# A change to a kernel

A Trainium2 kernel in raw Bass. Each change is traced through the code before it is run; then its result is given, and at the end why.

## The inputs

From the reference program:

~~~python
D_MODEL = 1024
BATCH = 1
SEQ = 256
DEPTH = 1
GRID_W = 64
CTX_LEN = 256
RET_HEADS = 8
RET_QK_DIM = 128
RET_V_DIM = 256
RET_QK = RET_HEADS * RET_QK_DIM
RET_V = RET_HEADS * RET_V_DIM
RET_CHUNK = 128
ROPE_BASE = 10000.0
CONV_DIM = D_MODEL
CONV_WIDTH = 31
N_BRANCHES = 2
N_GROUPS = 4
EXPERTS_PER_GROUP = 8
N_EXPERTS = N_GROUPS * EXPERTS_PER_GROUP
EXPERT_TOP_K = 2
EXPERT_FF = 512
LN_EPS = 1e-5
ALPHA = (2.0 * DEPTH) ** 0.25
BETA = (8.0 * DEPTH) ** -0.25
Q_OFF = 0
K_OFF = Q_OFF + RET_QK
V_OFF = K_OFF + RET_QK
G_OFF = V_OFF + RET_V
GLU_OFF = G_OFF + RET_V
GATE_OFF = GLU_OFF + 2 * CONV_DIM
IN_COLS = GATE_OFF + N_BRANCHES * D_MODEL
DEPTH_2 = 2
N_MIXERS = 2
RMS_EPS = 1e-6
GMLP_EXPAND = 2
GMLP_WIDTH = GMLP_EXPAND * D_MODEL
GMLP_CHUNK = 128
GMLP_GROUPS = 8
GMLP_GROUP_WIDTH = GMLP_WIDTH // GMLP_GROUPS
HEAD_DIM = 64
HEADS_PER_GROUP = D_MODEL // HEAD_DIM
DILATED_GROUPS = ((128, 1), (512, 4), (2048, 16))
N_DIL_GROUPS = len(DILATED_GROUPS)
def setup_inputs(seed=0):
    out = dict(first_inputs(seed))
    for name, value in second_inputs(seed + 1).items():
        if name != "x":
            out[name + "_2"] = value
    return out
def setup_inputs(seed=0):
    import zlib
    import numpy as np
    out = dict(_drawn_inputs(seed))
    spreads = {}
    factors = {'b_ada': 5.249,
     'b_in': 8.0,
     'conv_dw_b': 8.0,
     'conv_ln_g': 26.051,
     'conv_ln_b': 49.476,
     'b_conv_out': 32.61,
     'b_mix_out': 21.913,
     'b_router_grp': 22.998,
     'b_router_exp': 28.041,
     'a_ln_b_2': 5.443,
     'ret_decay_fwd': 3.601,
     'ret_decay_bwd': 3.572,
     'ln1_b': 2.957,
     'ln2_b': 3.235}
    for name, (base, spread) in spreads.items():
        noise = np.random.default_rng([zlib.crc32(name.encode()), seed]).standard_normal(out[name].shape)
        drawn = base * np.exp(spread * noise) if base else spread * noise
        out[name] = __import__('jax').numpy.asarray(drawn.astype(out[name].dtype))
    for name, factor in factors.items():
        out[name] = (out[name] * factor).astype(out[name].dtype)
    return out
~~~

## The kernel

This version passes the check below. Parts that the changes do not touch are left out, as marked.

~~~python
from contextlib import ExitStack
import numpy as np
import concourse.bass as bass
from concourse import mybir
F32 = mybir.dt.float32
F32R = mybir.dt.float32r
BF16 = mybir.dt.bfloat16
ALU = mybir.AluOpType
ACT = mybir.ActivationFunctionType
AX_X = mybir.AxisListType.X
P = 128
T = 256
NT = T // P
D = 1024
KC = D // P
W = 512
HALF_K = 512
UC = HALF_K // P
H = 8
DK = 128
DV = 256
TAPS = 31
# ... lines 23 to 34 left out
RING = 6
ARENA = 53200 - RING * UC * W
FLAG_AT = 16512
RING_AT = FLAG_AT + 32
ARENA_AT = RING_AT + 4 * RING * UC * W
# ... lines 40 to 80 left out
def build(nc, a, out):
    with ExitStack() as ctx:
        sems = {}
        def S(name):
            if name not in sems:
                sems[name] = ctx.enter_context(nc.semaphore(name))
            return sems[name]
        arena = nc.alloc_sbuf_tensor_at("arena", [P, ARENA], F32, offset=ARENA_AT)
        at = [0]
        def carve(*shape, on=None):
            n = int(np.prod(shape))
            o = at[0] if on is None else on
            if on is None:
                at[0] += n
                assert at[0] <= ARENA, at[0]
            v = arena[:, o:o + n]
            if len(shape) == 2:
                v = v.rearrange("p (a b) -> p a b", a=shape[0])
            if len(shape) == 3:
                v = v.rearrange("p (a b c) -> p a b c", a=shape[0], b=shape[1])
            if len(shape) == 4:
                v = v.rearrange("p (a b c d) -> p a b c d", a=shape[0], b=shape[1], c=shape[2])
            return v, o
        def single_pass(name, *shape, on=None):
            return nc.alloc_sbuf_tensor_at(name, [P] + list(shape), F32R, offset=RING_AT if on is None else ARENA_AT + 4 * on)
        ring = nc.alloc_sbuf_tensor_at("ring", [P, RING, UC, W], F32, offset=RING_AT)
        aux, _ = carve(AUXN, W)
        x, o_x = carve(NT, D)
        XT, o_XT = carve(16, T)
        XT2, o_XT2 = carve(8, T)
        _, o_ml = carve(2048)
        z_pad, o_zp = carve(KC, T + 2 * PAD)
        tmp, o_tmp = carve(6, W)
        qT, o_qT = carve(H, T)
        kT, o_kT = carve(H, T)
        v_lat, o_v = carve(NT, H * DV)
        k_ctx, o_kc = carve(NT, D)
# ... lines 118 to 121 left out
        conv, _ = carve(KC, T, on=o_ml)
        cz, _ = carve(NT, D, on=o_zp)
        z_tok, _ = carve(2, NT, W, on=o_S + 2048)
        roped, _ = carve(2, NT, W, on=o_XT2)
        o_lo, _ = carve(NT, 4 * DV, on=o_kc)
        o_hi, _ = carve(NT, 4 * DV, on=o_XT2)
        sg, _ = carve(NT, H * DV, on=o_vc)
        gates, _ = carve(NT, 2048, on=o_v)
        mod_tail, _ = carve(3072, on=o_S)
        gate_f, _ = carve(D, on=o_kT + D)
        uT, _ = carve(16, T, on=o_v)
        x_ctx, _ = carve(NT, D, on=o_vc)
        rows16 = arena[0:32, o_tmp:o_tmp + P]
        bias_raw, _ = carve(W, on=o_tmp + 2048)
        bias_cols, _ = carve(36, on=o_tmp + 512)
        b_cols, _ = carve(2 * KC, on=o_tmp + 560)
# ... lines 138 to 179 left out
        flag = nc.alloc_sbuf_tensor_at("flag", [1, 1], mybir.dt.int32, offset=FLAG_AT)
        ps = ctx.enter_context(nc.psum_tensor("ps", [P, 8, W], F32))
        def pair(p):
            return ps[:, 2 * p:2 * p + 2, :]
# ... lines 184 to 189 left out
        def stream(name, w, cols, nk):
            first[name] = len(units)
            for t, c in enumerate(cols):
# ... lines 193 to 290 left out
        for tt in range(NT):
# ... lines 292 to 321 left out
        for tt in range(NT):
# ... lines 323 to 358 left out
        free0 = o_XT2 + 2048
        b_qT, _ = carve(2, KC, T, on=o_XT)
        b_kT, _ = carve(2, KC, T, on=free0)
        b_v, _ = carve(NT, D, on=free0 + 4096)
        b_acc, _ = carve(DIL, NT, HEADS, HD, on=free0 + 6144)
        b_z, _ = carve(NT, D, on=free0 + 12288)
        b_p, _ = carve(4, 384, on=free0 + 14336)
        b_pT, _ = carve(2, 4, 384, on=free0 + 15872)
        b_t2, _ = carve(NT, W, on=free0 + 18944)
        b_rope, _ = carve(2, NT, W, on=free0 + 19968)
        b_nm, _ = carve(DIL, NT, HEADS, on=o_sm)
        b_s, _ = carve(DIL, NT, HEADS, on=o_sm + 96)
        b_e, _ = carve(DIL, NT, HEADS, on=o_sm + 192)
        b_q, _ = carve(NT, HEADS, on=o_sm + 288)
        a_v, _ = carve(NT, 2048, on=free0)
        a_u, _ = carve(NT, 2048, on=free0 + 4096)
        a_z, _ = carve(NT, 2048, on=free0 + 8192)
        a_ws, _ = carve(KC, P, on=free0 + 12288)
        a_wsT, _ = carve(KC, P, on=free0 + 13312)
        a_tri, _ = carve(P, on=free0 + 14336)
        a_bs, _ = carve(KC, on=free0 + 14336 + P)
        a_bsr = arena[0:KC, free0 + 14600:free0 + 14600 + P]
        y2, _ = carve(NT, D, on=free0 + 6144)
        xt2_hi = single_pass("xt2_hi", KC, T, on=o_XT2)
        xt2_lo = single_pass("xt2_lo", KC, T, on=free0 + 22016)
        yt_hi = single_pass("yt_hi", 16, T, on=o_XT)
        yt_lo = single_pass("yt_lo", 16, T, on=free0)
        ot_hi = single_pass("ot_hi", KC, T, on=o_XT)
        ot_lo = single_pass("ot_lo", KC, T, on=o_XT + KC * T)
        w_hi2 = [single_pass("w_hi2_%d" % i, UC, W, on=(RING2 + i - RING) * UC * W) for i in range(2)]
        w_hi2.append(single_pass("w_hi2_2", UC, W, on=free0 + 24064))
        w_hi_ahead = [single_pass("w_hi_ahead%d" % i, UC, W, on=on) for i, on in enumerate((o_kc, o_vc))]
        ln2_g, _ = carve(D, on=o_XT + 2048)
        ln2_b, _ = carve(D, on=o_XT + 3072)
        pre0, _ = carve(D, on=o_XT2)
        gain0, _ = carve(D, on=o_bias - 512)
        bias0, _ = carve(D, on=o_cn)
        x_pre1, _ = carve(NT, D, on=o_kc)
        gain1, _ = carve(2, W, on=o_vc)
        h1, _ = carve(NT, D, on=o_vc + 2048)
        squares, _ = carve(4, NT)
        row_scale, _ = carve(2, NT)
        w_lo2 = single_pass("w_lo2", RING2, UC, W)
        ut_lo = [single_pass("ut_lo_lat", KC, T, on=o_x), single_pass("ut_lo_ctx", KC, T, on=o_cn)]
        bias_parts = single_pass("bias_parts", W, on=o_bias)
        bias_lead = single_pass("bias_lead", W, on=o_tmp + 2560)
        hot = single_pass("hot", 32, on=o_la)
        rt_lo = single_pass("rt_lo", 16, T, on=o_qT)
        cv_lo = single_pass("cv_lo", KC, T, on=o_tmp)
        o_log = o_cn + 2 * NT * T
        s_cols = [carve(KC, 2, 16, on=o_kT)[0], carve(KC, 2, 16, on=o_log)[0]]
# ... lines 410 to 416 stand in the diff
        weighted, _ = carve(T, on=free0 + 5700)
        hT, _ = carve(FF // P, SLOTS, on=free0 + 7424)
        gate_act, _ = carve(FF // P, SLOTS, on=free0 + 7936)
        gate_up_out, _ = carve(FF, on=free0 + 8192)
        ye_hi = single_pass("ye_hi", W, on=free0 + 9216)
        ye_lo = single_pass("ye_lo", W, on=free0 + 9728)
        ye, _ = carve(W, on=free0 + 9216)
        extra = [carve(UC, W, on=on)[0] for on in (o_S + 2048, o_S, o_XT2, o_XT + 2048)]
# ... lines 425 to 433 stand in the diff
        before_b = nc.alloc_sbuf_tensor_at("before_b", [P, P], BF16, offset=ARENA_AT + 4 * (free0 + 5960))
        hits_b = nc.alloc_sbuf_tensor_at("hits_b", [P, NT, NE], BF16, offset=ARENA_AT + 4 * (free0 + 6032))
        ones_b = nc.alloc_sbuf_tensor_at("ones_b", [P, P], BF16, offset=ARENA_AT + 4 * (free0 + 4736))
        spare, _ = carve(2)
        iota, _ = carve(T, on=free0 + 4352)
        before, _ = carve(P, on=free0 + 4608)
        slot_of, _ = carve(NT, NE, on=free0 + 4928)
        most, _ = carve(2, on=free0 + 4992)
        flag_f = arena[0:1, free0 + 5000:free0 + 5001]
        comb, _ = carve(NT, NE, on=free0 + 6144)
        rt, o_rt = carve(1024, on=free0 + 6300)
        h_tok, _ = carve(NT, D, on=free0 + 8192)
        assert free0 + 8192 + 2048 <= o_v + 4096
        norm_eps = [LN_EPS] * (H // 2) + [LN_EPS, LN_EPS, LN_EPS, RMS_EPS, LN_EPS, RMS_EPS, RMS_EPS, RMS_EPS]
        def suffix(rd):
            return "_b" if rd else ""
        def done_base(rd):
            return PER_ROUND * (rd - 1) if rd else n_before
        def full_of(s_, rd):
            return S("w_full%d%s" % (s_, suffix(rd) if s_ < RING2 else ""))
        def filled_times(s_, rd):
            return NE // 2 * (rd - 1) if rd and s_ < RING2 else fills_before[s_] + NE // 2 * rd
        def weights(odd, k, second=False):
            if second and not odd and k < EXTRA:
                return extra[k]
            s_ = expert_slot(odd, k)
            return ring[:, s_] if s_ < RING else homes[s_ - RING]
        MOE_NORM = H // 2 + 2
        block = ctx.enter_context(nc.Block())
        @block.sync
        def _(sp):
# ... lines 465 to 469 left out
            sp.dma_start(rows16[16:32], a["b_ada"][0:1, 0:2 * D].rearrange("o (k p) -> (o k) p", p=P)).then_inc(S("load_rows"), 16)
# ... lines 471 to 478 left out
            for part in range(2):
                for name, b in (("in", a["b_in"]), ("tail", a["b_ada"][0:1, 2 * D:6 * D]), ("conv", a["b_conv_out"]), ("mix", a["b_mix_out"])):
                    r = 32 * part + BIAS_ROWS[name]
# ... lines 482 to 511 left out
                ahead = [at_unit["tail", 1, 0], at_unit["tail", 1, 1], at_unit["tail", 2, 0]]
                if n in ahead:
                    sp.wait_ge(S("retT_turned"), 4)
                    expert_unit(0, 1, ahead.index(n), 0)
                if n == at_unit["tail", 6, 0]:
                    sp.wait_ge(S("merged"), 2)
                    for k in (4, 5):
                        expert_unit(0, 1, k, 0)
                if n == n_before - 1:
                    sp.wait_ge(S("unit_done"), end_of("conv", 1))
                    sp.wait_ge(S("mT_turned"), 2)
                    sp.dma_start(iota, a["c_iota"]).then_inc(S("load_slots"), 16)
                    sp.dma_start(before, a["c_before"]).then_inc(S("load_slots"), 16)
                if n == 3:
                    sp.dma_start(x, a["x"][0].rearrange("(t p) c -> p t c", p=P)).then_inc(S("load_x"), 16)
                if n == 5:
                    sp.dma_start(x_ctx, a["ctx"][0].rearrange("(t p) c -> p t c", p=P)).then_inc(S("load_ctx"), 16)
                if n == at_unit["glu", 1, 0]:
                    for name, v in zip(names[0:2], views[0:2]):
                        sp.dma_start(v, a[name]).then_inc(S("load_rope"), 16)
                    sp.dma_start(wr[:, :, 0:NG], a["w_router_grp"][0].rearrange("(p k) g -> p k g", p=P)).then_inc(S("load_router"), 16)
                    sp.dma_start(wr[:, :, NG:36], a["w_router_exp"][0].rearrange("(p k) g -> p k g", p=P)).then_inc(S("load_router"), 16)
                    sp.dma_start(br[:, 0:NG], a["b_router_grp"].broadcast_to([P, NG])).then_inc(S("load_router"), 16)
                    sp.dma_start(br[:, NG:36], a["b_router_exp"].broadcast_to([P, NE])).then_inc(S("load_router"), 16)
            def next_pair(e, rd):
                for odd in range(2):
                    for k in range(6):
                        sp.wait_ge(S("unit_done" + suffix(rd)), e * 6 + (done_base(rd) - 12 + 6 * odd + k + 1))
                        expert_unit(e, odd, k, rd)
            def second_pair():
                sp.wait_ge(S("h_ready"), NT)
                for k in range(2):
# ... lines 544 to 550 stand in the diff
                    expert_unit(4 if k < EXTRA else 2, 0, k, 0)
                for k in range(6):
                    sp.wait_ge(S("unit_done"), n_before + 6 + k + 1)
                    expert_unit(2, 1, k, 0)
            def third_pair():
                for odd in range(2):
                    for k in range(0 if odd else EXTRA, 6):
                        sp.wait_ge(S("unit_done"), n_before + 12 + 6 * odd + k + 1)
                        expert_unit(4, odd, k, 0)
            def first_pair():
                sp.wait_ge(S("unit_done"), end_of("mix", 1))
                for k in range(2):
                    expert_unit(0, 0, k, 0)
                expert_unit(0, 1, 3, 0)
                for k in range(2, 6):
                    sp.wait_ge(S("unit_done"), max(n for n in range(n_before) if slots_of[n] == expert_slot(0, k)) + 1)
                    expert_unit(0, 0, k, 0)
            def stream_round(rd):
                if rd == 0:
                    first_pair()
                else:
                    if rd == 1:
                        sp.wait_ge(S("unit_done"), n_before + n_moe)
                    else:
                        sp.wait_ge(S("unit_done_b"), done_base(rd))
                    for odd in range(2):
                        for k in range(6):
                            expert_unit(0, odd, k, rd)
                if rd:
                    next_pair(2, rd)
                    next_pair(4, rd)
                else:
                    second_pair()
                    third_pair()
                    for v, name in ((ln2_g, "ln2_g"), (ln2_b, "ln2_b"), (pre0, "norm_pre_2")):
                        sp.dma_start(v, a[name][0:1].broadcast_to([P, D])).then_inc(S("load_gains"), 16)
# ... lines 587 to 622 left out
        def _(pe):
# ... lines 624 to 631 left out
            def gemm_unit(name, t, j, hi, lo, nk=2, bias=None, at=0, half=None):
# ... lines 633 to 645 left out
                for tt in range(NT):
# ... lines 647 to 650 left out
                    if half is not None and j == nk - 1 and tt == 0:
                        mm.then_inc(S(half), 1)
                mm.then_inc(S("unit_done"), 1)
            def gemm_parts(name, t, key, hi, lo, nk=2, half=None):
                for j in range(nk):
                    gemm_unit(name, t, j, hi, lo, nk, half=half)
# ... lines 657 to 942 left out
            def turn_h(tt):
                pe.wait_ge(S("h_ready"), tt + 1)
                o = claim(("eT", tt))
                for k in range(KC):
                    mm = pe.transpose(o[:, k // 4, P * (k % 4):P * (k % 4 + 1)], h_moe[:, tt, P * k:P * (k + 1)], ident)
# ... lines 948 to 954 left out
            def turn_logits():
# ... lines 956 to 959 left out
                mm.then_inc(S("logits_turned"), 1)
# ... lines 961 to 976 left out
            def most_filled():
                pe.wait_ge(S("most_ready"), 1)
                claim("most")
                pe.transpose(ps[0:1, 2 * plan["most"][0], 0:P], most[:, 0:1], ident).then_inc(S("most_turned"), 1)
# ... lines 981 to 983 left out
                s_ = expert_slot(odd, k)
                if order == "second" and not odd and k < EXTRA:
                    pe.wait_ge(S("extra_full%d" % (k // 2)), 32)
                else:
                    missed = s_ in EVEN_SLOTS[:EXTRA] and order != "first" and not (rd and s_ < RING2)
                    pe.wait_ge(full_of(s_, rd), e * 8 + 16 * (filled_times(s_, rd) + 1 - missed))
            def gate_up_product(e, odd, rd, order):
                if not odd:
                    for half in range(2):
                        pe.wait_ge(S("x_half%d" % half), e + NE * rd + 2)
                for j in range(2):
                    for k in (2 * j, 2 * j + 1):
                        arrived(e, odd, k, rd, order)
                    for c in range(UC):
                        for i in range(2):
                            for q in range(2):
                                x_ = x_pair[:, UC * j + c, SLOTS * odd + 32 * q:SLOTS * odd + 32 * (q + 1)]
                                mm = pe.matmul(ps[SLOTS * i + 32 * q:SLOTS * i + 32 * (q + 1), 0, :], x_, weights(odd, 2 * j + i, order == "second")[:, c, :],
                                               start=(j == 0 and c == 0), stop=(j == 1 and c == UC - 1))
                            if c == UC - 1:
                                mm.then_inc(S("unit_done" + suffix(rd)), 1)
            def down_product(e, odd, rd, order):
                for j in range(2):
                    arrived(e, odd, 4 + j, rd, order)
                    for r in range(2):
                        for half in range(2):
                            for q in range(2):
                                mm = pe.matmul(ps[SLOTS * half + 32 * q:SLOTS * half + 32 * (q + 1), 3, :], hT[:, 2 * j + r, 32 * q:32 * (q + 1)],
                                               weights(odd, 4 + j)[:, 2 * r + half, :], start=(j == 0 and r == 0), stop=(j == 1 and r == 1))
                    mm.then_inc(S("unit_done" + suffix(rd)), 1)
            def gather(e, half, rd):
# ... lines 1015 to 1024 stand in the diff
                    for part in (ye_hi, ye_lo):
                        for j in range(2):
                            s_ = slice(SLOTS * j, SLOTS * (j + 1))
                            mm = pe.matmul(y[tt][:, j, :], selT[s_, P * tt:P * (tt + 1)], part[s_, :],
                                           start=(begin and part is ye_hi), stop=False, skip_group_check=True)
                mm.then_inc(S("scattered"), 1)
            def scatter_whole(rd):
                pe.wait_ge(S("ye_whole"), rd + 1)
                for tt in range(NT):
                    for j in range(2):
                        s_ = slice(SLOTS * j, SLOTS * (j + 1))
                        mm = pe.matmul(y[tt][:, j, :], selT[s_, P * tt:P * (tt + 1)].bitcast(F32), ye[s_, :],
                                       start=False, stop=False, skip_group_check=True)
                mm.then_inc(S("scattered"), 1)
            def expert(e, odd, rd, order="later", head=False, begin=False, tail=False):
                gi = e + (odd + NE * rd)
                gate_up_product(e, odd, rd, order)
                if not head:
                    pe.wait_ge(S("ye_hi"), e + (odd + (NE - 1) * rd))
                    pe.wait_ge(S("ye_lo"), e + (odd + (NE - 1) * rd))
                    scatter(begin)
                pe.wait_ge(S("selw_ready"), gi + 1)
                for tt in range(NT):
                    mm = pe.transpose(ps[:, 3, P * tt:P * (tt + 1)], selw[:, tt].rearrange("p a s -> p (a s)"), ident)
                mm.then_inc(S("sel_turned"), 1)
                pe.wait_ge(S("gate_up_left"), gi + 1)
                for c in range(FF // P):
                    mm = pe.transpose(ps[:, 1, P * c:P * (c + 1)], gate_up_out[:, P * c:P * (c + 1)], ident)
                mm.then_inc(S("gate_up_turned"), 1)
                if not tail:
                    gather(e + 2, odd, rd)
                pe.wait_ge(S("selT"), gi + 1)
                pe.wait_ge(S("slot_weight"), gi + 1)
                pe.wait_ge(S("hT_ready"), gi + 1)
                down_product(e, odd, rd, order)
            def experts(rd):
                gather(0, 0, rd)
                gather(0, 1, rd)
                if rd == 0:
                    most_filled()
                order = "later" if rd else "first"
                expert(0, 0, rd, order, head=True)
                expert(0, 1, rd, order, begin=(rd == 0))
                for odd in range(2):
                    expert(2, odd, rd, "later" if rd else "second")
                with pe.Fori(4, NE - 3, 2) as e:
                    for odd in range(2):
                        expert(e, odd, rd)
# ... lines 1073 to 1079 stand in the diff
            pe.wait_ge(S("flag_set"), 1)
            more = pe.value_load(flag[0:1, 0:1], min_val=0, max_val=1)
            with pe.If(more > 0):
                for rd in range(1, ROUNDS):
                    experts(rd)
                pe.wait_ge(S("hi_restored"), AHEAD)
            first_tile("a", "aT", h_tok, "a_in_ready")
            for t in range(1, 8):
                gemm_parts("a", t, ("a", t), xt2_hi, xt2_lo)
            pe.wait_ge(S("load_gmlp"), 64)
            for c in range(2):
                o = claim(("wsT", c))
                for j in range(4):
                    mm = pe.transpose(o[:, 0, P * j:P * (j + 1)], a_ws[:, 4 * c + j, :], ident)
                if c == 1:
                    mm = pe.transpose(o[:, 1, 0:KC], a_bsr, ident[0:KC, 0:KC])
                mm.then_inc(S("wsT_turned"), 1)
            pe.wait_ge(S("wsT_ready"), 2)
            pe.wait_ge(S("v_normed"), 1)
            for i in range(4):
                o = claim(("sv", i))
                for tt in range(NT):
                    for g in (2 * i, 2 * i + 1):
                        mm = pe.matmul(o[:, tt, 256 * (g % 2):256 * (g % 2 + 1)], a_wsT[:, g, :],
                                       a_v[:, tt, 256 * g:256 * (g + 1)], start=True, stop=True)
                mm.then_inc(S("sv_done"), 1)
            def turn_y(c):
                pe.wait_ge(S("y_gated"), c + 1)
                turn(("yT", c), lambda tt, j: a_z[:, tt, W * c + P * j:W * c + P * (j + 1)], "yT_turned")
            gemm_parts("a", 8, ("a", 8), xt2_hi, xt2_lo)
            for t in range(9, 12):
                gemm_parts("a", t, ("a", t), xt2_hi, xt2_lo)
# ... lines 1112 to 1117 left out
            gemm_parts("a_out", 1, ("a_out", 1), yt_hi, yt_lo, nk=4, half="y_half")
# ... lines 1119 to 1178 left out
            gemm_unit("b_out", 1, 1, ot_hi, ot_lo, half="y_half")
        @block.vector
        def _(dve):
# ... lines 1182 to 1218 left out
            def norm_gain_bias(v, g, b, chunks, begin=0):
                for c in range(begin, chunks):
                    cols = slice(W * c, W * (c + 1))
                    row = row_ready(dve, (g, c))
                    for tt in range(NT):
                        link(dve.scalar_tensor_tensor(v[:, tt, cols], v[:, tt, cols], mv[:, tt, 0:1], row, ALU.subtract, ALU.mult))
# ... lines 1225 to 1263 left out
            link(dve.tensor_tensor(lg, lg, la[:, 2, :], ALU.subtract))
# ... lines 1265 to 1273 left out
            def rest_part(name, c, hi, lo, key=None, f=None):
                dve.wait_ge(S("part_lead"), lead_no(name, c))
                def part(v, f):
# ... lines 1277 to 1279 left out
                freed(dve.tensor_tensor(part(lo, 4 * c if f is None else f), src, part(hi, 4 * c).bitcast(F32), ALU.subtract), key)
            def own_remainder(n):
                m, w = part_of(n)
                dve.wait_ge(S("w_hi_full"), m + 1)
                dve.tensor_tensor(w_lo2[:, slots_of[n]], ring[:, slots_of[n]], w[:, :, :].bitcast(F32), ALU.subtract).then_inc(S("w_lo_vector"), 1)
# ... lines 1285 to 1310 left out
            def u_rest(s, c):
                dve.wait_ge(S("u_hi"), 2 * s + c + 1)
                f = KC * s + 4 * c
                dve.tensor_tensor(ut_lo[s][:, 4 * c:4 * c + 4, :], uT[:, f:f + 4, :], yt_hi[:, f:f + 4, :].bitcast(F32), ALU.subtract).then_inc(S("u_split"), 1)
# ... lines 1315 to 1347 left out
            def conv_taps(n):
                for m in range(taps_done[0], min(taps_done[0] + n, TAPS * KC)):
                    half, j = m // (4 * TAPS), m % (4 * TAPS) // 4
                    k = 4 * half + m % 4
                    if m % (4 * TAPS) == 0:
                        pair_evacuated(dve, ("zT", half))
                        if half == 0:
# ... lines 1355 to 1464 left out
            def head_norm(i):
# ... lines 1466 to 1469 left out
                for h in (2 * i, 2 * i + 1):
                    for tt in range(NT):
                        link(dve.tensor_scalar(dst[:, tt, DV * (h % 4):DV * (h % 4 + 1)], o[:, h % 2, DV * tt:DV * (tt + 1)],
                                               head_mv[:, h % 2, tt, 0:1], head_rstd[:, h % 2, tt:tt + 1], ALU.subtract, ALU.mult))
                settle()
                free_pair(("av", i))
            def gate_heads(half):
                dve.wait_ge(S("silu_g"), 2 * half + 2)
                v = sg[:, :, D * half:D * (half + 1)]
                dve.tensor_tensor(v, v, (o_lo, o_hi)[half], ALU.mult).then_inc(S("ret_ready"), 1)
# ... lines 1480 to 1520 left out
            def rest_ret(c):
                dve.wait_ge(S("part_lead"), lead_no("retT", c))
                f = (KC + 4 * c) % (2 * KC)
                freed(dve.tensor_tensor(rt_lo[:, f:f + 4, :].rearrange("p k (t n) -> p t k n", t=NT), buf(("retT", c)).rearrange("p t (k n) -> p t k n", k=4),
                                        yt_hi[:, f:f + 4, :].bitcast(F32).rearrange("p k (t n) -> p t k n", t=NT), ALU.subtract), ("retT", c))
# ... lines 1526 to 1557 left out
            def merge(t):
# ... lines 1559 to 1561 left out
                freed(dve.tensor_tensor(v, gates[:, :, D + W * t:D + W * (t + 1)], buf(("conv", t)), ALU.mult), ("conv", t))
# ... lines 1563 to 1594 left out
            ln1_g, ln1_b = gain_rows("ln1_g"), gain_rows("ln1_b")
            link(dve.tensor_tensor(two(gain_h), ln1_g, two(gt[:, 2 * D:3 * D]), ALU.mult))
            link(dve.tensor_tensor(two(bias_rows), ln1_b, two(gt[:, 2 * D:3 * D]), ALU.mult))
            settle()
            def by_rows(v):
                return v.rearrange("p (q k) -> p q k", k=KC)
            def by_blocks(v):
                return v.rearrange("p (k q) -> p q k", k=KC)
            link(dve.tensor_tensor(by_blocks(bias_h), by_rows(bias_rows), by_rows(gt[:, D:2 * D]), ALU.add))
            lo_of("mix", 1, 1)
            def add_mixed(t, tt):
                cols = slice(W * t, W * (t + 1))
                v = h_moe[:, tt, cols]
                pair_evacuated(dve, ("tail", t))
                ins = dve.tensor_tensor(v, buf(("mix", t))[:, tt, :], gt[:, cols], ALU.mult)
                if tt == 1:
                    freed(ins, ("mix", t))
                    pair_evacuated(dve, ("mix", t))
                else:
                    link(ins)
                    settle()
                link(dve.scalar_tensor_tensor(x[:, tt, cols], x[:, tt, cols], ALPHA, v, ALU.mult, ALU.add))
                settle()
                link(dve.bn_stats(stats[:, tt, t, :], x[:, tt, cols]))
            def ln1_asked(tt):
                settle()
                link(dve.bn_aggr(mv[:, tt, :], stats[:, tt, 0:2, :]))
                settle()
                dve.tensor_scalar(ms[:, tt:tt + 1], mv[:, tt, 1:2], LN_EPS, None, ALU.add).then_inc(S("power_asked"), 1)
            def expert_input(tt):
                v = h_moe[:, tt, :]
                link(dve.scalar_tensor_tensor(by_blocks(v), by_rows(x[:, tt, :]), mv[:, tt, 0:1], by_rows(gain_h), ALU.subtract, ALU.mult))
# ... lines 1627 to 1638 stand in the diff
                add_mixed(0, tt)
            dve.wait_ge(S("unit_done"), end_of("mix", 1))
            add_mixed(1, 0)
            ln1_asked(0)
            expert_input(0)
# ... lines 1644 to 1656 stand in the diff
            rank, _ = carve(NEG, on=rank_at)
            link(dve.tensor_scalar(rank, row_fb[:, 1, 0:NEG], -(T - NEG - 1.0), None, ALU.add))
            dve.wait_ge(S("logits_turned"), 1)
            freed(dve.tensor_tensor(lgt, buf("router")[:, :, 2 * P:2 * P + 36], br.unsqueeze(1).broadcast_to([P, NT, 36]), ALU.add), "router")
            pair_evacuated(dve, "router")
            oo = [o_rt]
            def rb(*shape):
                v, _ = carve(*shape, on=oo[0])
                oo[0] += int(np.prod(shape))
                return v
            g_max, g_e, g_sum, g_hit, g_first = rb(NT), rb(NT, NG), rb(NT), rb(NT, NG), rb(NT)
            pick, l8, m1, hit1, hit2, m2, e2, wsum, w1, w2 = rb(NT, NG, NEG), rb(NT, NEG), rb(NT), rb(NT, NEG), rb(NT, NEG), rb(NT), rb(NT), rb(NT), rb(NT), rb(NT)
            l8b, c8, m8 = rb(NT, NEG), rb(NT, NEG), rb(NT, NEG)
            def one(ins):
                link(ins)
                settle()
            def wide(v, n):
                return v.unsqueeze(2).broadcast_to([P, NT, n])
            def first_max(hit, src, mx, n):
                one(dve.tensor_reduce(mx, src, AX_X, ALU.max))
                one(dve.tensor_tensor(hit, src, wide(mx, n), ALU.is_equal))
                one(dve.tensor_tensor(hit, hit, rank[:, 0:n].unsqueeze(1).broadcast_to([P, NT, n]), ALU.mult))
                one(dve.tensor_reduce(g_first, hit, AX_X, ALU.max))
                one(dve.tensor_tensor(hit, hit, wide(g_first, n), ALU.is_equal))
            gl = lgt[:, :, 0:NG]
            first_max(g_hit, gl, g_max, NG)
            dve.tensor_tensor(g_e, gl, wide(g_max, NG), ALU.subtract).then_inc(S("router_exp"), 1)
            el = lgt[:, :, NG:36].rearrange("p t (g e) -> p t g e", g=NG)
            for tt in range(NT):
                link(dve.tensor_tensor(pick[:, tt], el[:, tt], g_hit[:, tt].unsqueeze(2).broadcast_to([P, NG, NEG]), ALU.mult))
            settle()
            for tt in range(NT):
                link(dve.tensor_reduce(l8[:, tt], pick[:, tt].rearrange("p g e -> p e g"), AX_X, ALU.add))
            settle()
            first_max(hit1, l8, m1, NEG)
            one(dve.tensor_scalar(l8b, hit1, -3.0e38, None, ALU.mult))
            one(dve.tensor_tensor(l8b, l8b, l8, ALU.add))
            first_max(hit2, l8b, m2, NEG)
            dve.tensor_tensor(e2, m2, m1, ALU.subtract).then_inc(S("router_exp"), 1)
# ... lines 1696 to 1725 left out
            def overfull():
                dve.wait_ge(S("most_turned"), 1)
                dve.tensor_reduce(flag_f, ps[0:1, 2 * plan["most"][0], 0:P], AX_X, ALU.max).then_inc(S("pair_free%d" % plan["most"][0]), 1)
                pair_evacuated(dve, "most")
                dve.tensor_scalar(flag[0:1, 0:1], flag_f, float(SLOTS), None, ALU.is_ge).then_inc(S("flag_set"), 1)
            def norm_residual():
                for tt in range(NT):
                    v = two(x[:, tt, :])
                    link(dve.scalar_tensor_tensor(v, v, mv[:, tt, 0:1], ln1_g, ALU.subtract, ALU.mult))
# ... lines 1735 to 1741 left out
            def select(e, rd):
                for odd in range(2):
                    for tt in range(NT):
                        ins = dve.tensor_scalar(sel[:, tt, SLOTS * odd:SLOTS * (odd + 1)], slots_from(rd), slot_of[:, tt, bass.ds(e + odd, 1)], None, ALU.is_equal)
# ... lines 1746 to 1751 left out
            def second_half(e, rd):
                dve.wait_ge(S("gathered"), e + NE * rd + 2)
                dve.tensor_copy(x_pair[:, UC:KC, :].rearrange("p k s -> p (k s)"), ps[:, 0, :]).then_inc(S("x_half1"), 2)
            def expert(e, odd, rd, head=False, tail=False):
                gi = e + (odd + NE * rd)
                if not head:
                    dve.wait_ge(S("ye_hi"), e + (odd + (NE - 1) * rd))
                    dve.scalar_tensor_tensor(ye_lo[:, :], ps[:, 3, :], slot_weight[:, 0:1], ye_hi[:, :].bitcast(F32),
                                             ALU.mult, ALU.subtract).then_inc(S("ye_lo"), 1)
# ... lines 1761 to 1764 left out
                dve.tensor_scalar(selT[:, :], ps[:, 3, 0:T], 0.0, None, ALU.is_gt).then_inc(S("selT"), 1)
                dve.wait_ge(S("gate_act"), gi + 1)
                dve.tensor_tensor(hT[:, :, :], ps[:, 1, :].rearrange("p (c g s) -> p c g s", c=FF // P, g=2)[:, :, 1, :], gate_act, ALU.mult).then_inc(S("hT_ready"), 1)
# ... lines 1768 to 1816 left out
            def mixer_input(tt):
                link(dve.scalar_tensor_tensor(h_tok[:, tt, :], x[:, tt, :], mv[:, tt, 0:1], gain0, ALU.subtract, ALU.mult))
# ... lines 1819 to 1821 left out
            def rest_tokens(name, tt):
                dve.wait_ge(S("part_lead"), lead_no(name, tt))
                x_ = slice(P * tt, P * (tt + 1))
                freed(dve.tensor_tensor(xt2_lo[:, :, x_].rearrange("p (c k) n -> p c k n", c=2), buf((name, tt)).rearrange("p c (k n) -> p c k n", k=4),
                                        xt2_hi[:, :, x_].bitcast(F32).rearrange("p (c k) n -> p c k n", c=2), ALU.subtract), (name, tt))
            def norm_x(tt):
                link(dve.scalar_tensor_tensor(x[:, tt, :], x[:, tt, :], mv[:, tt, 0:1], ln2_g, ALU.subtract, ALU.mult))
# ... lines 1829 to 1899 left out
            def normed_product(tt, dst, key, gain):
                link(dve.scalar_tensor_tensor(dst[:, tt, 0:W], y2[:, tt, 0:W], rstd[:, tt:tt + 1], gain[:, 0, :], ALU.mult, ALU.mult))
                return dve.scalar_tensor_tensor(dst[:, tt, W:D], buf(key)[:, tt, :], rstd[:, tt:tt + 1], gain[:, 1, :], ALU.mult, ALU.mult)
# ... lines 1903 to 1937 left out
            def join_ahead(c):
# ... lines 1939 to 1944 left out
                for g in range(DIL):
                    ins = dve.tensor_tensor(heads_of(b_e[:, g], c), q, heads_of(b_nm[:, g], c), ALU.subtract)
# ... lines 1947 to 2052 left out
        def _(pool):
# ... lines 2054 to 2066 left out
            def remainders_to(end):
                for n in by_pool:
# ... lines 2069 to 2072 left out
                    for k in range(UC):
                        ins = pool.tensor_tensor(w_lo2[:, slots_of[n], k, :], ring[:, slots_of[n], k, :], w[:, k, :].bitcast(F32), ALU.subtract)
# ... lines 2075 to 2118 left out
        def _(act):
            def evacuate(key, dst, view=None, func=ACT.Copy):
# ... lines 2121 to 2136 left out
            def leading_part(n):
                act.wait_ge(S("w_full%d" % slots_of[n]), 16 * fills[n])
                act.activation(part_of(n)[1][:, :, :], ring[:, slots_of[n]], ACT.Copy).then_inc(S("w_hi_full"), 1)
            def lead_part(name, c, dst, key=None):
                act.wait_ge(S(name + "_turned"), c + 1)
                act.activation(chunks(dst, c), four(buf(key or (name, c))), ACT.Copy).then_inc(S("part_lead"), 1)
# ... lines 2143 to 2148 left out
            def product_rows(name, t, i):
# ... lines 2150 to 2154 left out
                act.activation(mod_rows[name != "ada"][:, i % 2, :], buf((name, t))[:, 0, :], ACT.Copy).then_inc(S("mod_rows"), 1)
            act.wait_ge(S("rows_turned"), 1)
            act.activation(sT, buf("turn_rows")[:, 0, 0:16], ACT.Silu).then_inc(S("silu_c"), 1)
            act.activation(b_cols, buf("turn_rows")[:, 0, 16:32], ACT.Copy).then_inc(S("b_cols"), 1)
            act.activation(cwT, buf("turn_rows")[:, 1, 0:256].rearrange("p (k n) -> p k n", k=KC), ACT.Copy).then_inc(S("pair_free%d" % plan["turn_rows"][0]), 1)
# ... lines 2160 to 2166 left out
            def lead_u(n):
                act.wait_ge(S("u_ready"), n + 1)
                act.activation(yt_hi[:, 4 * n:4 * n + 4, :], uT[:, 4 * n:4 * n + 4, :], ACT.Copy).then_inc(S("u_hi"), 1)
# ... lines 2170 to 2202 left out
            def decay_keys(h):
# ... lines 2204 to 2208 left out
                for tt in range(NT):
                    for d in range(2):
                        ins = act.activation(kd[:, tt, d, :], k_ctx[:, tt, DK * h:DK * (h + 1)], ACT.Copy, scale=wdec[:, d, tt, h:h + 1])
# ... lines 2212 to 2311 left out
            def lead_ret(c):
                act.wait_ge(S("retT_turned"), c + 1)
                f = (KC + 4 * c) % (2 * KC)
                act.activation(yt_hi[:, f:f + 4, :].rearrange("p k (t n) -> p t k n", t=NT), four(buf(("retT", c))), ACT.Copy).then_inc(S("part_lead"), 1)
# ... lines 2316 to 2332 left out
            lead("ret", 0, 2)
            product_rows("tail", 0, 4)
            lead("ret", 0, 3)
            spread(0)
            lead("ret", 1, 0)
            product_rows("tail", 1, 5)
            act.wait_ge(S("cz_normed"), 1)
            act.activation(cz, cz, ACT.Silu).then_inc(S("cz_ready"), 1)
            lead("ret", 1, 1)
            spread(1)
            lead("ret", 1, 2)
            product_rows("tail", 2, 6)
            spread(2)
            lead("ret", 1, 3)
            product_rows("tail", 3, 7)
            lead("conv", 0, 0)
            spread(3)
            for c in range(2):
                lead_part("cvT", c, xt2_hi)
            lead("conv", 0, 1)
            lead("conv", 1, 0)
            product_rows("tail", 4, 8)
            lead("conv", 1, 1)
            spread(4)
            lead_part("mT", 0, ot_hi)
            lead("mix", 0, 0)
            product_rows("tail", 5, 9)
            lead_part("mT", 1, ot_hi)
            spread(5)
            lead("mix", 1, 0)
            lead("mix", 0, 1)
            lead("mix", 1, 1)
# ... lines 2365 to 2388 stand in the diff
            act.activation(spare[:, 0:1], minus_half[:, 0:1], ACT.Exp)
            act.wait_ge(S("router_exp"), 1)
            g_e, _ = carve(NT, NG, on=o_rt + NT)
            e2, _ = carve(NT, on=o_rt + NT + NT * NG + NT + NT * NG + NT + NT * NG * NEG + NT * NEG + NT + 2 * NT * NEG + NT)
            act.activation(g_e, g_e, ACT.Exp).then_inc(S("router_exped"), 1)
            act.wait_ge(S("router_exp"), 2)
            act.activation(e2, e2, ACT.Exp).then_inc(S("router_exped"), 1)
            act.activation(spare[:, 1:2], minus_half[:, 0:1], ACT.Silu)
            def first_half(e, rd):
                act.wait_ge(S("gathered"), e + NE * rd + 1)
                act.activation(x_pair[:, 0:UC, :].rearrange("p k s -> p (k s)"), ps[:, 2, :], ACT.Copy).then_inc(S("x_half0"), 2)
            def rows_by_pair(v):
                return v.rearrange("p (j r q) -> p j q r", j=2, r=2)
            def pairs_of(v):
                return v.rearrange("p (j q r) -> p j q r", j=2, r=2)
            def output_whole(rd):
                act.wait_ge(S("unit_done" + suffix(rd)), 6 * NE + done_base(rd))
                act.activation(ye, ps[:, 3, :], ACT.Copy, scale=slot_weight[:, 0:1]).then_inc(S("ye_whole"), 1)
            def hi_ahead(i, again):
                n = first["a"] + i
                k = slots_of[n]
                if again:
                    act.wait_ge(S("w_full%d_b" % k), 16 * (NE // 2 * (ROUNDS - 1) + 1))
                else:
                    act.wait_ge(S("w_full%d" % k), 16 * fills[n])
                act.activation(part_of(n)[1][:, :, :], ring[:, k], ACT.Copy).then_inc(S("hi_restored" if again else "w_hi_full"), 1)
            def expert(e, odd, rd, head=False):
                gi = e + (odd + NE * rd)
                done = e * 6 + (6 * odd + done_base(rd))
                if not head:
                    act.wait_ge(S("unit_done" + suffix(rd)), done)
                    act.activation(ye_hi[:, :], ps[:, 3, :], ACT.Copy, scale=slot_weight[:, 0:1]).then_inc(S("ye_hi"), 1)
                act.wait_ge(S("unit_done" + suffix(rd)), done + 4)
                act.activation(rows_by_pair(gate_up_out), pairs_of(ps[:, 0, :]), ACT.Copy).then_inc(S("gate_up_left"), 1)
                act.wait_ge(S("sel_turned"), gi + 1)
                act.activation(weighted, ps[:, 3, 0:T], ACT.Copy, accum_out=slot_weight[:, 0:1]).then_inc(S("slot_weight"), 1)
                act.wait_ge(S("gate_up_turned"), gi + 1)
                act.activation(gate_act, ps[:, 1, :].rearrange("p (c g s) -> p c g s", c=FF // P, g=2)[:, :, 0, :], ACT.Silu).then_inc(S("gate_act"), 1)
# ... lines 2427 to 2451 left out
            def lead_tokens(name, tt):
                act.wait_ge(S(name + "_turned"), tt + 1)
                act.activation(xt2_hi[:, :, P * tt:P * (tt + 1)].rearrange("p (c k) n -> p c k n", c=2),
                               buf((name, tt)).rearrange("p c (k n) -> p c k n", k=4), ACT.Copy).then_inc(S("part_lead"), 1)
            def square(junk, src, i, tt):
                act.activation(junk, src, ACT.Square, scale=D ** -0.5, accum_out=squares[:, i, tt:tt + 1]).then_inc(S("squared"), 1)
# ... lines 2458 to 2461 left out
            def first_product(key, nk):
                act.wait_ge(S("unit_done"), end_of(key[0], key[1], nk))
                freed(act.activation(y2[:, :, 0:W], buf(key), ACT.Copy), key)
                pair_evacuated(act, key)
                for tt in range(NT):
                    square(y2[:, tt, W:D], y2[:, tt, 0:W], 1, tt)
            def last_product(key, nk, half):
                act.wait_ge(S("squared"), 6 * half - 2)
                for tt in range(NT):
                    if tt == 0:
                        act.wait_ge(S("y_half"), half)
                    else:
                        act.wait_ge(S("unit_done"), end_of(key[0], key[1], nk))
                    square(y2[:, tt, W:D], buf(key)[:, tt, :], 2, tt)
# ... lines 2476 to 2502 left out
            for t in range(20):
                g = BGROUP[t]
                leading_to(end_of("b", t) - 1)
                if BKIND[t] in "vz":
                    act.wait_ge(S("unit_done"), end_of("b", t))
                    if BKIND[t] == "v":
# ... lines 2509 to 2511 left out
                        scaled(dst, ("b", t), 1, ACT.Copy)
# ... lines 2513 to 2519 left out
                for what, g, c in slots[t]:
                    if what == "turn":
                        n = 4 * g + c
                        for i in range(2):
# ... lines 2524 to 2526 left out
                            freed(act.activation(b_pT[:, c % 2, 2 * i:2 * i + 2, :], buf(("turn", g, c, i))[:, :, 0:384], ACT.Copy), ("turn", g, c, i))
# ... lines 2528 to 2548 left out
def bias_columns():
    out = np.zeros((P, 36), np.float32)
    r = np.arange(32)
    for part in range(2):
        out[32 * part + r, r] = 1
        out[32 * part + r, 32] = 1 - 2 * part
        out[32 * part + r, 33] = part
        out[32 * part + BIAS_ROWS["tail"] + 4:32 * part + BIAS_ROWS["tail"] + 6, 34] = 1
# ... lines 2557 to 2596 left out
def kernel(**inputs):
# ... lines 2598 to 2606 left out
    out = nc.dram_tensor("out_0", (1, T, D), F32, kind="ExternalOutput").ap()
# ... lines 2608 to 2610 left out
~~~

## The check

Each version is built for the chip and then run in the instruction-level simulator with its race detector on. The run must end, and the outputs must be finite and agree with the reference within bounds. A version can fail by a data race, a semaphore race, a deadlock, NaN or inf, wrong values, a read of memory that it has not written, or a refusal by the build. The simulator fills memory that was never written with NaN and refuses most reads of bytes that still belong to an earlier tile. The race detector takes semaphore waits and drains, with what follows from them, as order. Queue order serves between TensorE's matmuls and transposes, except in the row-tile case below; on another engine it does not order a compute instruction's write after an earlier compute instruction's read, whatever the distance. It also counts as data races, when nothing orders them, two engines on one PSUM bank and 32-partition quadrant, reads included; two matmuls from different row tiles of one tiling mode into one bank and quadrant; and two Pool instructions in which different Q7 cores both read or both write the same 16 partitions, the cores being counted from each operand's start partition. A wait on an engine's compute instruction covers its earlier compute instructions. Most reads of SBUF or PSUM bytes last written under another tensor's name are refused, padding included.

## Change 1, to the kernel above

~~~diff
--- before.py
+++ after.py
@@ -410,7 +410,7 @@
         pick = [carve(2, P, on=o_kT + 1024)[0], carve(2, P, on=o_log + 256)[0]]
         mod_rows = [carve(2, W, on=o_qT)[0], carve(2, W, on=o_tmp + 2048)[0]]
         x_pair, _ = carve(KC, P, on=free0 + 3072)
-        sel = nc.alloc_sbuf_tensor_at("sel", [P, NT, P], BF16, offset=ARENA_AT + 4 * (free0 + 4096))
+        sel, _ = carve(NT, P, on=free0 + 4096)
         selw, _ = carve(NT, 2, SLOTS, on=free0 + 5120)
         selT = single_pass("selT", T, on=free0 + 5376)
         slot_weight, _ = carve(2, on=free0 + 5696)
@@ -425,9 +425,7 @@
         logits_T, _ = carve(NT, P, on=free0 + 3072)
         homes = [carve(UC, W, on=on)[0] for on in (o_kc, o_vc, o_vc + 2048, o_XT, o_v, o_v + 2048)]
         assert o_kc == o_v + 4096 and o_vc == o_kc + 2048 and o_vc + 4096 == o_S
-        h_parts = [nc.alloc_sbuf_tensor_at("h_part%d" % i, [P, NT, D], BF16, offset=ARENA_AT + 4 * (free0 + 1024 * i)) for i in range(3)]
-        h_rest, _ = carve(NT, D, on=o_XT + 2048)
-        h_moe, _ = carve(NT, D, on=o_qT)
+        h_moe, _ = carve(NT, D, on=free0)
         gain_h, _ = carve(D, on=o_cn)
         bias_h, _ = carve(D, on=o_kT)
         bias_rows, _ = carve(D, on=o_kT + D)
@@ -544,7 +542,6 @@
                     extra_unit(k)
                 sp.wait_ge(S("routed"), NT)
                 extra_unit(2)
-                sp.wait_ge(S("h_left"), 4)
                 extra_unit(3)
                 for k in range(6):
                     sp.wait_ge(S("unit_done"), n_before + k + 1)
@@ -1015,10 +1012,9 @@
                 pe.wait_ge(S("sel_ready"), e + NE * rd + 2)
                 for k in range(UC * half, UC * (half + 1)):
                     o_ = P * (k % UC)
-                    for i, part in enumerate(h_parts):
-                        for tt in range(NT):
-                            mm = pe.matmul(ps[:, 0 if half else 2, o_:o_ + P], part[:, tt, P * k:P * (k + 1)], sel[:, tt, :],
-                                           start=(i == 0 and tt == 0), stop=(i == 2 and tt == NT - 1))
+                    for tt in range(NT):
+                        mm = pe.matmul(ps[:, 0 if half else 2, o_:o_ + P], h_moe[:, tt, P * k:P * (k + 1)], sel[:, tt, :],
+                                       start=(tt == 0), stop=(tt == NT - 1))
                 mm.then_inc(S("gathered"), 1)
             def scatter(begin):
                 for tt in range(NT):
@@ -1073,7 +1069,6 @@
                 for odd in range(2):
                     expert(NE - 2, odd, rd, tail=True)
                 scatter_whole(rd)
-            pe.wait_ge(S("h_left"), 4)
             pe.wait_ge(S("pair_free0"), entry0)
             pe.wait_ge(S("pair_free1"), entry1)
             experts(0)
@@ -1627,12 +1622,6 @@
                 settle()
                 power_ready()
                 dve.scalar_tensor_tensor(v, v, rstd[:, tt:tt + 1], bias_h, ALU.mult, ALU.add).then_inc(S("h_ready"), 1)
-            def h_first_rest(tt):
-                dve.wait_ge(S("h_part"), tt + 1)
-                dve.tensor_tensor(h_rest[:, tt, :], h_moe[:, tt, :], h_parts[0][:, tt, :], ALU.subtract).then_inc(S("h_left"), 1)
-            def h_second_rest(tt):
-                dve.wait_ge(S("h_part"), NT + tt + 1)
-                dve.tensor_tensor(h_parts[2][:, tt, :], h_rest[:, tt, :], h_parts[1][:, tt, :], ALU.subtract).then_inc(S("h_left"), 1)
             dve.wait_ge(S("load_x"), 32)
             dve.wait_ge(S("unit_done"), end_of("mix", 0))
             for tt in range(NT):
@@ -1644,13 +1633,9 @@
             add_mixed(1, 1)
             ln1_asked(1)
             expert_input(1)
-            h_first_rest(0)
             dve.wait_ge(S("load_slots"), 32)
             link(dve.tensor_copy(before_b[:, :], before))
             link(dve.memset(ones_b[:, :], 1.0))
-            h_first_rest(1)
-            h_second_rest(0)
-            h_second_rest(1)
             dve.wait_ge(S("load_router"), 64)
             dve.wait_ge(S("load_rope"), 32)
             rank_at = o_rt + 512
@@ -2365,24 +2350,16 @@
             act.wait_ge(S("merged"), 2)
             product_rows("tail", 6, 10)
             spread(6)
-            def h_lead(tt):
-                act.wait_ge(S("h_ready"), tt + 1)
-                act.activation(h_parts[0][:, tt, :], h_moe[:, tt, :], ACT.Copy).then_inc(S("h_part"), 1)
             def evacuate_h(tt):
                 act.wait_ge(S("eT_turned"), tt + 1)
                 evacuate(("eT", tt), XT2[:, :, P * tt:P * (tt + 1)].rearrange("p (c k) n -> p c k n", c=2), lambda p_: p_.rearrange("p c (k n) -> p c k n", k=4))
             def logits_left(tt):
                 act.wait_ge(S("routed"), tt + 1)
                 act.activation(logits_T[0:36, tt, :], buf("router")[0:36, tt, 0:P], ACT.Copy).then_inc(S("logits_left"), 1)
-            h_lead(0)
             evacuate_h(0)
             logits_left(0)
             product_rows("tail", 7, 11)
-            h_lead(1)
             evacuate_h(1)
-            for tt in range(NT):
-                act.wait_ge(S("h_left"), tt + 1)
-                act.activation(h_parts[1][:, tt, :], h_rest[:, tt, :], ACT.Copy).then_inc(S("h_part"), 1)
             logits_left(1)
             spread(7)
             act.wait_ge(S("half_set"), 1)
~~~

### Trace

1. The diff, hunk by hunk:
 - `sel` goes from BF16 (own name) to 256 fp32 words of the arena at free0+4096.
 - `h_parts` and `h_rest` go. `h_moe` moves from `o_qT` to free0.
 - SP loses `wait_ge(S("h_left"), 4)` before `extra_unit(3)`.
 - PE `gather` does 2 fp32 matmuls per k in place of 6 bf16 ones, and `h_left` goes before `experts(0)`.
 - DVE loses `h_first_rest` and `h_second_rest`, with their waits on `h_part`.
 - ACT loses `h_lead`, the `h_parts[1]` copies and their waits.

2. Space. free0 is `o_XT2 + 2048`, which is `o_ml`. `h_moe` takes free0..+2048, `x_pair` +3072..4096, `sel` +4096..4352, `iota` +4352..4608. The wider `sel` ends exactly where `iota` begins. No new carve advances `at[0]`.

3. Does `h_moe` at free0 meet `conv`, which sits on `o_ml`? The first write is `add_mixed(0, 0)` after `unit_done >= end_of("mix", 0)`. The conv product, fed through `cz` and its transposes, precedes the mix product in the data flow, so `conv` has been consumed. `o_hi` and `roped` are 2048 words on `o_XT2` and end at free0. The later tenants `a_v`, `yt_lo` and `b_kT` share the place `h_parts` had, with the same PE gather as last reader.

4. Operands of the gather. Stationary `h_moe[:, tt, 128 columns]` is [128,128] fp32; moving `sel[:, tt, :]` is [128,128] fp32. For k=0 the output is bank 2 columns 0..127, for k=3 384..511, for k=7 bank 0 384..511. Each k has start at tt=0 and stop at tt=1, in turn. The Trainium skill (PSUM) says a first matmul clears bits and not data over the bank, and no other group there is open, so finished columns stay. The 0/1 selection keeps the values; the three-part bf16 sum served the same purpose.

5. Who writes `h_moe` before PE reads it? `expert_input` increments `h_ready`, and `turn_h(tt)` waits for tt+1, so PE has seen both halves before the experts. `sel_ready` covers `sel`. Both are written and read under the arena's name.

6. `extra[3]` is at `o_XT + 2048`, formerly also `h_rest`. Its other earlier tenant is `ot_lo`, read by the mix matmuls. SP waits `h_ready >= 2`, which DVE reaches only after `end_of("mix", 1)`. The removed wait guarded only `h_rest`; this place closes.

7. `h_left` and `h_part` have no printed user left after the change, so no printed wait starves. The expert scratch `hT` at free0+7424 no longer overlaps `h_moe`.

8. The removed DVE waits need a second look: what else did `h_part` order? In the old ACT stream, `h_lead(0)` stood after `product_rows("tail", 6, 10)` and `spread(6)`. Passing `h_part >= 1` therefore told DVE that the tail-6 rows had been written, spread by PE and evacuated. What does DVE write next in that neighbourhood?

9. Addresses. `o_zp` = free0+2048. With `z_pad` 8·(256+2·PAD), and 31 taps giving PAD 15, its size is 2288, so `o_tmp` = free0+4336. `mod_rows[1]` on `o_tmp + 2048` is free0+6384..7408. Index 10 % 2 = 0 gives tail 6 the half 6384..6896; index 11 gives tail 7 the half 6896..7408. `rank_at = o_rt + 512` is free0+6812, with 8 words to 6820. `rank` lies inside the half that tail 6 uses.

10. The write is `link(dve.tensor_scalar(rank, row_fb[:, 1, 0:NEG], ...))`, before `dve.wait_ge(S("logits_turned"), 1)`. The later router writes stand behind `logits_turned`, hence behind `logits_left`, which ACT issues after `spread(6)`. Only `rank` is ahead of that wait. `before_b` (5960..6024) and `ones_b` (4736..4800) miss the rows.

11. Which remaining waits might cover `rank`?
 - `load_router` and `load_rope` are loads issued at the glu unit, early.
 - `load_slots` is issued after `end_of("conv", 1)` and `mT_turned`; neither implies the tail-6 spread.
 - `add_mixed` waits for tail pairs 0 and 1 only, and `ln1` uses `gt[:, 2D:3D]`, which is tail 4 and 5.
 - `power_ready` answers `power_asked`. The contiguous ACT lines from `lead("mix", 1, 1)` to `half_set` contain no such answer, so it does not come from ACT there.

12. Does `unit_done >= end_of("mix", 1)` imply the tail-6 spread? ACT makes `lead("mix", 1, 1)` before `product_rows("tail", 6, 10)`. `gate_f` and `bias_rows` share `o_kT + D`, and DVE finishes with `bias_rows` just before `lo_of("mix", 1, 1)`. If `spread(6)` fills `gate_f`, that fits tail 6 running after the last mix unit. The PE order itself is in left-out lines, so this is strong evidence and not proof.

13. With that order, PE ends mix 1; DVE runs both `add_mixed(1, ...)` and `expert_input`, then writes `rank`. Meanwhile ACT writes the tail-6 rows and PE reads them. DVE time usually makes its write late, but nothing printed orders it after ACT's write or PE's read. Previously `h_first_rest(0)` carried that order.

14. Weighing. The moved `h_moe`, the fp32 gather and the `extra[3]` load close by steps 3 to 6. The fault met first would be `rank` against the tail-6 half of `mod_rows[1]`, unordered between DVE and ACT/PE. A left-out wait in `power_ready` or a PE order with tail 6 ahead of mix 1 could still cover it. The forecast is a data race, with real doubt.

Verdict before the run: it fails with a data race (chance of passing: 42 in 100).

### Result

The version failed with a data race.

~~~text
RaceCondition: Single-core race (core 0)
WRITE(arena_49) without proper synchronization with prior op READ(arena_49) which is PE instruction #2095, but this WRITE is only synchronized with PE instructions through #2081.
Prior Instruction I-3477 :  PE Matmult out=[dt.float32@ps_set+2560:[[4096, 128], [1, 512]]] in=[dt.float32@arena_49_set+16624:[[40912, 128], [1, 512]], dt.float32@arena_49_set+37360:[[40912, 128], [1, 128]]] start_tensor_calc=False stop_tensor_calc=True tile_size=(128, 128) tile_position=(0, 0)  update:S[mod_spread]++1
Current Instruction I-10292 : DVE TensorScalarPtr wait:S[load_rope]>=32 out=[dt.float32@arena_49_set+17052:[[40912, 128], [1, 8]]] in=[dt.float32@arena_49_set+38640:[[40912, 128], [1, 8]], -247] op0=AluOpType.add reverse0=False op1=AluOpType.bypass reverse1=False apply_transpose=False is_tensor_scalar_addr=False is_scalar_tensor_tensor=False is_tensor_tensor_scan=False negate_second_output=False  update:S[dve_step]++1
~~~

## Trying a fix

Step 13 found it: DVE I-10292 writes `rank` at 17052, inside the tail-6 half at 16624 that PE I-3477 reads. DVE's synchronization reaches PE #2081, short of #2095. Moving `rank` behind `logits_turned` supplies the missing order.

~~~diff
--- before.py
+++ after.py
@@ -1641,6 +1641,6 @@
             rank_at = o_rt + 512
             rank, _ = carve(NEG, on=rank_at)
+            dve.wait_ge(S("logits_turned"), 1)
             link(dve.tensor_scalar(rank, row_fb[:, 1, 0:NEG], -(T - NEG - 1.0), None, ALU.add))
-            dve.wait_ge(S("logits_turned"), 1)
             freed(dve.tensor_tensor(lgt, buf("router")[:, :, 2 * P:2 * P + 36], br.unsqueeze(1).broadcast_to([P, NT, 36]), ALU.add), "router")
             pair_evacuated(dve, "router")
~~~

The logits transposes likely wait for `logits_left`, which ACT raises after `spread(6)`, so `logits_turned` covers the tail-6 read. `first_max` still reads `rank` after settled steps, and no count or address changes. The remaining risk is another order that the removed `h_part` or `h_left` waits carried into left-out lines, or a fault in the fp32 gather that this race hid. Passing is likelier than not. Chance of passing: 77 in 100.

The patched version passed the check.

The pass confirms that `logits_turned` orders the `rank` write after the PE read; the patched version was not run on a chip. The patch cures the fault and keeps all of change 1. It gives up issuing the small `rank` write before the logits transposes finish. The forecast's "likely wait for `logits_left`" guessed at the left-out body of `turn_logits`. A DVE wait on `mod_spread` could also serve, but its count is not printed.

## Why change 1 failed

By the check's rules, a wait on an engine's compute instruction covers its earlier compute instructions. Before the change, DVE's wait on `h_part` in `h_first_rest(0)` was met by ACT's `h_lead(0)`, issued after `spread(6)`; that protected `rank`.

The overview page of the Trainium skill says that engines run in parallel and that unsynchronised access to the same memory is a real hazard. A chip could therefore spread overwritten values, or lose `rank` to ACT's row write.

The trace in hindsight. The forecast of a data race was right. Steps 8 to 11 decided it: they recover the order that `h_part` carried, place `rank` inside the half that tail 6 uses, and find no remaining wait. The message's addresses agree with this for free0 = 10240.

Step 6 is incomplete in "Its other earlier tenant is `ot_lo`". `XT` and `yt_hi`, each 16·256 = 4096 words on `o_XT`, also cover `o_XT + 2048`. The patched version keeps the removal of that wait and passed.

Steps 8, 12 and 13 leaned on the left-out body of `spread` and on the PE order, and step 10 on the left-out body of `turn_logits`; "DVE time usually makes its write late" in step 13 was a guess. The failed run settles the doubt of step 14: no hidden wait covered the read.

To carry over. When a change deletes a producer and consumer pair with its waits, list what the other engine had issued or waited for before the removed increment, and check the reads and writes after the removed wait, until another wait restores the order, against those buffers by address.
